# A change to a kernel

A Trainium2 kernel in raw Bass. Each change is traced through the code before it is run; then its result is given, and at the end why.

## The inputs

From the reference program:

~~~python
D_MODEL = 1024
BATCH = 1
SEQ = 512
DEPTH = 2
DEC_BATCH = 8
DEC_SEQ = 1
PAST_LEN = 256
PAGE_SIZE = 128
N_EVEN = (DEPTH + 1) // 2
N_ODD = DEPTH // 2
H_A = 4
DK_A = 64
DV_A = 2 * DK_A
Q_BLOCK = 128
H_B = 4
DK_B = 64
DV_B = 128
MLSTM_CHUNK = 128
GATE_CAP = 15.0
D_RNN = 1280
N_BLK = 5
BW = D_RNN // N_BLK
CONV_W = 4
LRU_C = 8.0
D_FF = -(-8 * D_MODEL // (3 * 256)) * 256
ALPHA = (2.0 * DEPTH) ** 0.25
BETA = (8.0 * DEPTH) ** -0.25
ALIBI_SLOPES = np.array([2.0 ** (-8.0 * (h + 1) / H_A) for h in range(H_A)], np.float32)
EVEN_SIZES = [H_A * 2 * DK_A, H_A * 2 * DK_A, H_A * DV_A, H_B * DK_B, H_B * DK_B, H_B * DV_B, H_B * DV_B, H_B, H_B]
EVEN_SPLITS = np.cumsum(EVEN_SIZES)[:-1].tolist()
P_EVEN = sum(EVEN_SIZES)
D_MIX_EVEN = H_A * DV_A + H_B * DV_B
kernel_name = "hybrid_diffattn_mlstm_rglru_decoder_step"
~~~

The reference program's inputs, by name, type and shape:

~~~text
x_prompt: float32 [1, 512, 1024]
x_sample: float32 [8, 1, 1024]
cache_k: float32 [1, 20, 128, 4, 2, 64]
cache_v: float32 [1, 20, 128, 4, 128]
state_C: float32 [1, 8, 4, 128, 64]
state_n: float32 [1, 8, 4, 64]
state_m: float32 [1, 8, 4]
state_h: float32 [1, 8, 1280]
state_conv: float32 [1, 8, 3, 1280]
page_table: int32 [8, 2]
c_prompt: float32 [1, 1024]
c_sample: float32 [8, 1024]
w_ada: float32 [2, 1024, 6144]
b_ada: float32 [2, 6144]
ln_g: float32 [2, 2, 1024]
ln_b: float32 [2, 2, 1024]
w_in_even: float32 [1, 1024, 3080]
w_out_even: float32 [1, 1024, 1024]
lam: float32 [1, 4, 64]
attn_norm_g: float32 [1, 128]
mlstm_norm_g: float32 [1, 4, 128]
b_i: float32 [1, 4]
b_f: float32 [1, 4]
w_in_odd: float32 [1, 1024, 2560]
w_out_odd: float32 [1, 1280, 1024]
conv_w: float32 [1, 4, 1280]
conv_b: float32 [1, 1280]
w_a: float32 [1, 5, 256, 256]
b_a: float32 [1, 1280]
w_x: float32 [1, 5, 256, 256]
b_x: float32 [1, 1280]
lru_lambda: float32 [1, 1280]
w_ffn_in: float32 [2, 1024, 5632]
w_ffn_out: float32 [2, 2816, 1024]
~~~

## The kernel

This version passes the check below. Parts that the changes do not touch are left out, as marked.

~~~python
from contextlib import ExitStack
import math
import numpy as np
import concourse.bass as bass
from concourse import mybir
F32 = mybir.dt.float32
F32R = mybir.dt.float32r
I32 = mybir.dt.int32
ACT = mybir.ActivationFunctionType
ALU = mybir.AluOpType
AX = mybir.AxisListType
P = 128
D = 1024
KD = D // P
# ... lines 15 to 35 left out
NRAW, NSPLIT, NGRP = 4, 2, 4
SLOT = 2048
# ... lines 38 to 78 left out
def plan():
# ... lines 80 to 85 left out
    def stage(name, n, k, m, uses):
        s = Stage(name, n, k, m, uses)
        s.c0, s.g0 = stage.c, one.g
        s.chunks = [s.c0 + c for c in range(n)]
        s.groups = [[s.g0 + c * uses + m for m in range(uses)] for c in range(n)]
# ... lines 91 to 100 left out
    st["ada0"].chunks[4:] = [5, 6, 7, 8]
    st["ein"].chunks[0] = st["ein"].c0 = 4
# ... lines 103 to 156 left out
        for hf in range(2):
# ... lines 158 to 161 left out
    for name, k, uses in (("oinx", 8, 2), ("wax", 4, 4), ("oing", 8, 2)):
        st[name] = Stage(name, 5, k, 256, uses)
        st[name].chunks, st[name].groups = [], []
        order.append(st[name])
    for name, c in MIX:
        s = st[name]
        s.chunks.append(stage.c)
# ... lines 169 to 171 left out
    for name in ("oinx", "wax", "oing"):
        st[name].c0, st[name].g0 = st[name].chunks[0], st[name].groups[0][0]
# ... lines 174 to 179 left out
def trunk(nc, a, o):
# ... lines 181 to 183 left out
    chunk_stage = {}
    for s in order:
        for c in s.chunks:
            chunk_stage[c] = s
    n_chunks = len(chunk_stage)
    def is_ada(c):
        return chunk_stage[c].name[:3] == "ada"
    split_seven = [st[f"fi{l}{hf}"].chunks[c] for l in range(2) for hf in range(2) for c in range(2 * (1 - hf), 11)]
    seven_index = {c: i for i, c in enumerate(split_seven)}
    split_chunks = [c for c in range(n_chunks) if not is_ada(c) and c not in seven_index]
# ... lines 194 to 200 left out
    slot_of, holder, held = {}, {}, [None, None]
    turn_of = 0
    for c in range(n_chunks):
        if c in seven_index:
            holder[c], held, turn_of = tuple(held), [c, c], 0
        elif c in split_index and c not in place:
            if c == st["oinx"].c0:
                turn_of = 0
            slot_of[c], holder[c] = turn_of, held[turn_of]
            held[turn_of] = c
            turn_of = 1 - turn_of
    def chunk_last_use(c):
        s = chunk_stage[c]
        return s.groups[s.chunks.index(c)][-1]
    def chunk_floats(c):
        s = chunk_stage[c]
        return s.k * s.m
    with ExitStack() as ctx:
        def sb(name, shape, dt=F32):
            return ctx.enter_context(nc.sbuf_tensor(name, shape, dt))
        def sem(name):
            return ctx.enter_context(nc.semaphore(name))
        raw = [sb(f"raw{i}", [P, SLOT]) for i in range(NRAW)]
        split_at = (nc.sbuf_base + 31) // 32 * 32
        whi = [sb(f"whi{i}", [P, SLOT], F32R) for i in range(NSPLIT)]
        wlo = [sb(f"wlo{i}", [P, SLOT], F32R) for i in range(NSPLIT)]
# ... lines 227 to 253 left out
        cF = nc.alloc_sbuf_tensor_at("cF", [P, KD, 32], F32, offset=base)
        OS = nc.alloc_sbuf_tensor_at("OS", [P, KR, 20], F32, offset=base)
        base += KD * 32 * 4
        smp = nc.alloc_sbuf_tensor_at("smp", [P, 20, NS], F32, offset=base)
        tS = nc.alloc_sbuf_tensor_at("tS", [P, 2, KR, NS], F32, offset=base)
        base += 20 * NS * 4
        def at(name, shape, off, dt=F32):
            return nc.alloc_sbuf_tensor_at(name, shape, dt, offset=base + off)
# ... lines 262 to 266 left out
        rstd = nc.alloc_sbuf_tensor_at("rstd", [P, 2, HT], F32, offset=CN0 + (C_MASK + 1624) * 4)
# ... lines 268 to 325 left out
        def slot(name, shape, i, off):
            return nc.alloc_sbuf_tensor_at(name, shape, F32, offset=split_at + 4 * (SLOT * i + off))
# ... lines 328 to 339 left out
        wbh = nc.alloc_sbuf_tensor_at("wbh", [P, 1408], F32R, offset=CN0 + C_MASK * 4)
        wbl = at("wbl", [P, 1408], O_L + 8 * HTB, F32R)
        wr = [[at(f"wr{i}{j}", [P, SLOT], off, F32R) for j, off in enumerate(offs)]
# ... lines 343 to 348 left out
        ts = [nc.alloc_sbuf_tensor_at("ts0", [P, 4, HT], F32, offset=CN0 + C_MASK * 4)]
        ts += [at(f"ts{i + 1}", [P, 4, HT], off * HTB) for i, off in enumerate((9, 2, 6))]
        tH = [at("tH0", [P, 4, HT], 22 * HTB, F32R), at("tH1", [P, 4, HT], O_L + 2 * HTB, F32R),
              nc.alloc_sbuf_tensor_at("tH2", [P, 4, HT], F32R, offset=CN0 + C_MASK * 4)]
# ... lines 353 to 359 stand in the diff
        YH = at("YH", [P, KR, 2, HT], 0, F32R)
        xc = at("xc", [P, KR, 2, HT], 10 * HTB)
        XL, YL = at("XL", [P, KR, 2, HT], 10 * HTB, F32R), at("YL", [P, KR, 2, HT], 10 * HTB, F32R)
# ... lines 363 to 367 left out
        gr = [nc.alloc_sbuf_tensor_at(f"gr{i}", [P, 2, HT], F32, offset=CN0 + C_MASK * 4 + i * HTB) for i in range(2)]
# ... lines 369 to 371 left out
        ytok = [at(f"ytok{i}", [P, D], i * 4096) for i in range(4)]
        ysamp = at("ysamp", [P, D], 16384)
        xsm = at("xsm", [P, KD, NS], O_L + 11 * HTB + 512)
        psum = [ctx.enter_context(nc.psum_tensor(f"ps{i}", [P, 2, 512], F32)) for i in range(NGRP)]
        raw_loaded = [sem(f"raw_loaded{i}") for i in range(NRAW)]
# ... lines 377 to 382 stand in the diff
        freed = [sem(f"psum_freed{i}") for i in range(NGRP)]
        consts_loaded, x_loaded, small_loaded = sem("consts_loaded"), sem("x_loaded"), sem("small_loaded")
# ... lines 385 to 434 left out
        def slot_free(eng, c, slot):
            before = holder[c] if c in slot_of else holder[c][slot]
            if before is None:
                return
            if before in seven_index and slot == 0:
                eng.wait_ge(product_filled, 5 * seven_index[before] + 4)
            else:
                wait_filled(eng, chunk_last_use(before))
        def block_free(eng, c, b):
            before = holder[c][b // 4]
            if before in seven_index and b < 5:
                eng.wait_ge(product_filled, 5 * seven_index[before] + b + 1)
            elif before in seven_index:
                wait_filled(eng, chunk_last_use(before) - (b == 5))
            else:
                slot_free(eng, c, b // 4)
# ... lines 451 to 457 stand in the diff
            if b == 1 or b == 2:
                return tH[b - 1][:, k], tL[b - 1][:, k]
# ... lines 460 to 465 left out
        def h_done(eng, k):
            s = st[f"fi{k // 22}{k // 11 % 2}"]
            g = s.g0 + 2 * (k % 11) + 1
            eng.wait_ge(freed[g % NGRP], g // NGRP + 1)
        def ff_buffers(s, c):
            if s.name[3] == "0" and c < 3:
                return silb0[c % 2], hb0[c % 2]
            return silb[c % 2], hb[c % 2]
        def in_u(c):
            return place.get(c) in ("u0", "u1")
        def weights(c):
            s = chunk_stage[c]
# ... lines 478 to 481 left out
        def u_pieces(c, hf):
            s = chunk_stage[c]
            n = s.k // 2
            r = raw[c % NRAW]
# ... lines 486 to 501 left out
        def settled(eng, s, n=1):
            landed[s] = landed.get(s, 0) + n
            eng.wait_ge(s, landed[s])
# ... lines 505 to 510 left out
        def weight_view(s):
            n = s.name
            if n[:3] == "ada":
                both = [a["w_ada"][l].rearrange("(e k p) (c m) -> c e p k m", e=2, p=P, m=512) for l in range(2)]
                named = [FIRST_BLOCKS[d] if d < FIRST else d for d in range(NBLK)]
                return [both[named[block_of(s, c)] // 12][named[block_of(s, c)] % 12][c % 2] for c in range(s.n)]
            if n == "ein":
                return a["w_in_even"][0][:, 0:E_COLS].rearrange("(k p) (c m) -> c p k m", p=P, m=256)
            if n == "eout":
                return a["w_out_even"][0].rearrange("(k p) (c m) -> c p k m", p=P, m=256)
            if n[:2] == "fi":
                l, hf = int(n[2]), int(n[3])
                v = a["w_ffn_in"][l].rearrange("(k p) (g c m) -> c p k g m", p=P, g=2, m=P)
                return v[hf * KH:(hf + 1) * KH]
            if n[:2] == "fo":
                l, hf = int(n[2]), int(n[3])
                return a["w_ffn_out"][l][hf * KH * P:(hf + 1) * KH * P].rearrange("(k p) (c m) -> c p k m", p=P, m=P)
            if n in ("oinx", "oing"):
                c0 = 0 if n == "oing" else DR
                return a["w_in_odd"][0][:, c0:c0 + DR].rearrange("(k p) (c m) -> c p k m", p=P, m=256)
            return a["w_out_odd"][0].rearrange("(k p) (c m) -> c p k m", p=P, m=P)
        N_SMALL = 15
        count = {}
        def raw_free(sp, gc, it=None):
            if gc < NRAW:
                return
            old = gc - NRAW
            step = 0 if it is None else it * NRAW
            if is_ada(old):
                t = chunk_stage[old]
                i = t.chunks.index(old)
# ... lines 542 to 546 left out
            elif old in seven_index:
                sp.wait_ge(seven_lo, 7 * seven_index[old] + 7)
# ... lines 549 to 551 left out
        def _(sp):
            def load(s, c, it=None):
                gc = s.chunks[c]
                slot = gc % NRAW
                raw_free(sp, gc, it)
                v = weight_view(s)
                if s.name[:2] == "fi":
                    src = v[bass.ds(c + it * NRAW, 1)].rearrange("a p k g m -> (a p) k g m") if it is not None else v[c]
                    dst = raw[slot][:].rearrange("p (k g m) -> p k g m", k=8, g=2)
                    for g in range(2):
                        sp.dma_start(dst[:, :, g], src[:, :, g]).then_inc(raw_loaded[slot], 16)
                else:
                    src = v[bass.ds(c + it * NRAW, 1)].rearrange("a p k m -> (a p) k m") if it is not None else v[c]
                    dst = raw[slot][:, 0:s.k * s.m].rearrange("p (k m) -> p k m", m=s.m)
                    kh = s.k // 2
                    sp.dma_start(dst[:, 0:kh], src[:, 0:kh]).then_inc(raw_loaded[slot], 16)
                    sp.dma_start(dst[:, kh:], src[:, kh:]).then_inc(raw_loaded[slot], 16)
            sp.dma_start(cn[:, 0:C_MASK], a["consts"][:, 0:C_MASK]).then_inc(consts_loaded, 16)
            sp.dma_start(xtok[:], a["x_prompt"][0].rearrange("(b p) d -> p b d", p=P)).then_inc(x_loaded, 16)
            for s in order:
                if s.name == "gate":
                    gc = s.c0
                    raw_free(sp, gc)
                    dst = raw[gc % NRAW][:, 0:64].rearrange("p (k g m) -> p k g m", k=8, g=2)
                    src = a["w_in_even"][0][:, E_COLS:E_COLS + 8].rearrange("(k p) (g m) -> p k g m", p=P, g=2)
                    for g in range(2):
                        sp.dma_start(dst[:, :, g], src[:, :, g]).then_inc(raw_loaded[gc % NRAW], 16)
# ... lines 579 to 581 left out
                if s.name == "oinx":
                    for name, c in MIX:
# ... lines 584 to 586 left out
                        gc = st[name].chunks[c]
                        raw_free(sp, gc)
                        dst = raw[gc % NRAW][:, 0:1024].rearrange("p (g k m) -> p g k m", g=2, m=256)
                        for g, w in enumerate(("w_a", "w_x")):
                            sp.dma_start(dst[:, g], a[w][0, c].rearrange("(k p) m -> p k m", p=P)).then_inc(raw_loaded[gc % NRAW], 16)
                    continue
                turn = s.c0 > 0 and is_ada(s.c0 - 1) != is_ada(s.c0)
                peel = NRAW + (s.name == "ein") if s.c0 == 0 or turn else 0
# ... lines 595 to 598 left out
                bodies = 0 if is_ada(s.c0) else (s.n - peel) // NRAW
                if bodies > 1:
                    with sp.Fori(0, bodies) as it:
                        for c in range(NRAW):
                            load(s, peel + c, it=it)
                    peel += bodies * NRAW
                for c in range(peel, s.n):
                    if s.c0 == 0 and c == NRAW:
# ... lines 607 to 625 left out
        use_gate = st["gate"].g0
        @block.gpsimd
        def _(pool):
# ... lines 629 to 787 left out
            def ln_center(r, hf):
                pool.wait_ge(mu_ready, 2 * r + hf + 1)
                for t in range(KD):
# ... lines 791 to 816 stand in the diff
                pool.tensor_tensor(gn[hf][:, :, HALF:HT], us[:, hf], bias, ALU.subtract).then_inc(gs_ready, 1)
                settled(pool, gs_ready)
            def token_sum(r, i):
                g0, g1 = gn[0][:], gn[1][:]
                if i == 0:
                    pool.wait_ge(n_ready, 16 * r + 12)
                    ins = pool.tensor_tensor(ts[0][:], g1[:, 0:4], g0[:, 0:4], ALU.subtract)
                elif i == 1:
                    pool.wait_ge(n_ready, 16 * r + 16)
                    wait_filled(pool, st[f"fi{r // 2}0"].g0 + 1)
                    ins = pool.tensor_tensor(ts[1][:], g1[:, 4:8], ts[0][:], ALU.subtract)
                elif i == 2:
                    wait_filled(pool, st[f"fi{r // 2}0"].g0 + 3)
                    ins = pool.tensor_tensor(ts[2][:], g1[:, 4:8], g1[:, 0:4], ALU.subtract)
                else:
                    ins = pool.tensor_tensor(ts[3][:], g0[:, 4:8], ts[1][:], ALU.subtract)
                ins.then_inc(t_sum, 1)
                settled(pool, t_sum)
            def ffn_sums(r):
                n0, n1 = st[f"fi{r // 2}0"].chunks, st[f"fi{r // 2}1"].chunks
                if r == 2:
                    pool.wait_ge(stored, 16 * stores[0])
# ... lines 839 to 862 stand in the diff
            for r in range(4):
                ln_sums(r)
                ln_center(r, 0)
                half_sums(r, 1)
                ln_center(r, 1)
                if r == 1:
# ... lines 869 to 872 left out
                    def low_xc(t):
                        pool.wait_ge(xch, t + 1)
                        pool.tensor_tensor(XL[:, t], xc[:, t], XH[:, t].bitcast(F32), ALU.subtract).then_inc(xcl, 1)
# ... lines 876 to 909 left out
                elif r < 3:
# ... lines 911 to 1102 left out
        def _(act):
            link = chain(act, act_step)
            def hi(c):
                if c >= n_chunks or is_ada(c):
                    return
                s = chunk_stage[c]
                act.wait_ge(raw_loaded[c % NRAW], 32 * (c // NRAW + 1))
# ... lines 1110 to 1112 left out
                elif where in ("u0", "bg", "u1"):
                    before = st["oing"] if s.name == "oout" else st["fi" + s.name[2:]]
                    wait_filled(act, chunk_last_use(before.chunks[-1]))
# ... lines 1116 to 1121 left out
                if where is not None:
                    f = chunk_floats(c)
                    nc.scalar.activation(flat(c)[0][:, 0:f], raw[c % NRAW][:, 0:f], ACT.Identity).then_inc(hi_done, 1)
# ... lines 1125 to 1127 left out
                slot_free(act, c, w)
                if s.name == "gate":
                    src = raw[c % NRAW][:, 0:64].rearrange("p (k g m) -> p k g m", k=8, g=2)
                    dst = whi[w][:, 0:1024].rearrange("p (k g m) -> p k g m", k=8, m=32)[:, :, 0:2, 0:4]
                    ins = nc.scalar.activation(dst, src, ACT.Identity)
                else:
                    f = chunk_floats(c)
                    ins = nc.scalar.activation(whi[w][:, 0:f], raw[c % NRAW][:, 0:f], ACT.Identity)
                ins.then_inc(hi_done, 1)
                settled(act, hi_done)
            def hi7(c, b):
# ... lines 1139 to 1146 stand in the diff
            act.dma_start(CR[1:9], a["c_sample"]).then_inc(c_loaded, 16)
            act.dma_start(BR[0:96], a["b_ada"].rearrange("l (r m) -> (l r) m", m=P)).then_inc(c_loaded, 16)
            act.dma_start(NR[0:1], a["attn_norm_g"]).then_inc(c_loaded, 16)
# ... lines 1150 to 1158 left out
            def split_u0():
                for t in range(KD):
                    if t == 2:
                        hi(st["ein"].chunks[0])
                    if t == 5:
                        hi(st["ein"].chunks[1])
# ... lines 1165 to 1204 left out
            def keep(r, t):
                act.wait_ge(kept_n, 8 * r + t + 1)
                nc.scalar.activation(xT[:, t], xT[:, t], ACT.Identity, scale=lnA[:, t, r:r + 1],
                                     bias=lnA[:, t, 4 + r:5 + r]).then_inc(x_ready, 1)
                settled(act, x_ready)
# ... lines 1210 to 1256 left out
            def silu_of(s, c, k):
                g = s.g0 + 2 * c
# ... lines 1259 to 1261 left out
                free(nc.scalar.activation(ff_buffers(s, c)[0][:], pT(g), ACT.Silu), g)
                act.wait_ge(freed[g % NGRP], g // NGRP + 1)
            def high_h(s, c, k):
                h_done(act, k)
                if k == 22:
                    act.wait_ge(stored, 16 * count["rows_stored"])
                nc.scalar.activation(HH[:, c], ff_buffers(s, c)[1][:], ACT.Identity).then_inc(hhi_ready, 1)
                settled(act, hhi_ready)
            def token_high(l, i):
# ... lines 1271 to 1275 left out
                elif i == 3:
                    wait_filled(act, st[f"fi{l}0"].g0 + 3)
# ... lines 1278 to 1285 left out
            def copy_product(s, c, k, j):
                i = seven_index[s.chunks[c]]
                g = s.g0 + 2 * c + 1
                act.wait_ge(product_filled, 5 * i + j + 1)
                sil, h = ff_buffers(s, c)
                if j == 0:
                    begin_y = s.g0 + 2 * c
                    act.wait_ge(freed[begin_y % NGRP], begin_y // NGRP)
                if j == 1:
                    act.wait_ge(hlo_ready, k - 1)
                    act.wait_ge(t_sum, 4 * (k // 22) + 4)
                if j == 2:
                    h_done(act, k - 2)
# ... lines 1299 to 1311 stand in the diff
            def ffn(l):
                for hf in range(2):
                    s = st[f"fi{l}{hf}"]
                    k0 = (2 * l + hf) * KH
                    ch = s.chunks
                    f0 = s.c0 + s.n
                    first = 0
                    if hf == 0:
                        if l == 0:
                            hi7(ch[2], 0)
                        silu_of(s, 0, k0)
                        if l == 1:
                            hi7(ch[2], 0)
                        hi7(ch[2], 1)
                        token_high(l, 0)
                        high_h(s, 0, k0)
                        silu_of(s, 1, k0 + 1)
                        token_high(l, 1)
                        hi7(ch[2], 2)
                        high_h(s, 1, k0 + 1)
                        hi7(ch[2], 3)
                        copy_product(s, 2, k0 + 2, 0)
                        copy_product(s, 2, k0 + 2, 1)
                        token_high(l, 2)
                        hi7(ch[2], 4)
                        copy_product(s, 2, k0 + 2, 2)
                        hi7(ch[2], 5)
                        hi7(ch[2], 6)
                        token_high(l, 3)
# ... lines 1341 to 1370 stand in the diff
                    for c in range(s.n):
                        if hf == 1 and 1 <= c < KD - 2:
                            squares(2 * l + 1, c - 1)
                        if hf == 1 and c < KD - 2 or hf == 0 and c < s.n - 2:
                            hi(s.c0 + c + 2)
                        elif hf == 0:
                            for b in range(4 * (c - s.n + 2), 7 if c == s.n - 1 else 4):
                                hi7(s.c0 + s.n, b)
# ... lines 1379 to 1389 left out
            for c in range(12):
                hi(st["ein"].chunks[1] + c + 1)
# ... lines 1392 to 1467 left out
            keep(1, 0)
            keep(1, 1)
# ... lines 1470 to 1476 left out
            keep(1, 2)
            keep(1, 3)
# ... lines 1479 to 1494 left out
            keep(1, 4)
            keep(1, 5)
# ... lines 1497 to 1523 left out
            keep(1, 6)
            keep(1, 7)
# ... lines 1526 to 1545 left out
        def middle_dve(dve, link, lo, block_rows, block_select, scale_and_shift, gate_plus_one):
# ... lines 1547 to 1569 left out
            link(v.tensor_tensor(x_f, x_f, rows[0:4, 2], ALU.subtract))
# ... lines 1571 to 1574 left out
            link(v.tensor_tensor(tok(rows[0:4, 4]), tok(rows[0:4, 0]), tok(rows[0:4, 3]), ALU.subtract))
# ... lines 1576 to 1683 left out
            def sample_gates():
# ... lines 1685 to 1687 left out
                link(v.tensor_tensor(sm8[0:NS, 16:20], ig, sm8[0:NS, 0:4], ALU.subtract))
                v.tensor_tensor(sm8[0:NS, 20:24], sm8[0:NS, 4:8], sm8[0:NS, 0:4], ALU.subtract).then_inc(dve_q, 1)
# ... lines 1690 to 1891 left out
            def low_mixed(i):
                t = MIXED[i]
                dve.wait_ge(mix_hi, i + 1)
                v.tensor_tensor(tok(ML[:, t]), tok(mxb[(i - (i > 3)) % 2]), tok(MH[:, t].bitcast(F32)), ALU.subtract).then_inc(mix_lo, 1)
# ... lines 1896 to 1926 left out
            v.tensor_tensor(samples(ML[:]), ms, samples(MH[:].bitcast(F32)), ALU.subtract).then_inc(mix_lo, 1)
# ... lines 1928 to 1936 left out
        def _(dve):
            link = chain(dve, dve_step)
            v = nc.vector
            def lo(c):
                if c >= n_chunks or is_ada(c):
                    return
                s = chunk_stage[c]
                w = split_index[c]
                dve.wait_ge(hi_done, w + 1)
                if in_u(c):
                    for src, high, low in u_pieces(c, int(place[c][1])):
                        ins = v.tensor_tensor(low, src, high.bitcast(F32), ALU.subtract)
# ... lines 1949 to 1951 left out
                if s.name == "gate":
                    src = raw[c % NRAW][:, 0:64].rearrange("p (k g m) -> p k g m", k=8, g=2)
                    vh = flat(c)[0][:, 0:1024].rearrange("p (k g m) -> p k g m", k=8, m=32)[:, :, 0:2, 0:4]
                    vl = flat(c)[1][:, 0:1024].rearrange("p (k g m) -> p k g m", k=8, m=32)[:, :, 0:2, 0:4]
                    ins = v.tensor_tensor(vl, src, vh.bitcast(F32), ALU.subtract)
                else:
                    f = chunk_floats(c)
                    wh, wl_ = flat(c)
                    ins = v.tensor_tensor(wl_[:, 0:f], raw[c % NRAW][:, 0:f], wh[:, 0:f].bitcast(F32), ALU.subtract)
                ins.then_inc(lo_done, 1)
                dve.wait_ge(lo_done, w + 1)
            def lo7(c, b):
                high, low = seven_block(b)
# ... lines 1965 to 1970 stand in the diff
            free(v.tensor_scalar(gA[:], ps(g)[:, 0, 96:97], 1.0 - LAM_INIT, None, ALU.mult), g)
            dve.wait_ge(freed[g % NGRP], g // NGRP + 1)
# ... lines 1973 to 1993 left out
            def decay_and_lambda():
# ... lines 1995 to 2009 left out
                link(v.tensor_tensor(lamr[0:1, 260:261], lamr[0:1, 259:260], lamr[0:1, 258:259], ALU.subtract))
# ... lines 2011 to 2033 left out
            def part(q, i):
                l, j = q // 2, q % 2
                return modT[l][:, (3 * j + i) * 8:(3 * j + i + 1) * 8]
            def gate_plus_one(l, j):
                gt = part(2 * l + j, 2)
                link(v.tensor_scalar(gt, gt, 1.0, None, ALU.add))
            def scale_and_shift(q):
                r = q - 1
                link(v.tensor_scalar(G9[:, q], part(q, 1), 1.0, None, ALU.add))
                if r >= 0:
# ... lines 2044 to 2046 left out
                    link(v.tensor_tensor(B9[:, q], B9[:, q], part(q, 0), ALU.add))
                    link(v.tensor_tensor(G9[:, q], G9[:, q], lg, ALU.mult))
            setup_dve()
            def first_scale_and_shift(i):
# ... lines 2051 to 2055 left out
                link(v.tensor_scalar(G9[:, 0, t], part(0, 1)[:, t], 1.0, None, ALU.add))
                link(v.tensor_copy(B9[:, 0, t], part(0, 0)[:, t]))
            def make_u0():
                def low(t):
                    dve.wait_ge(uhi_ready, t + 1)
                    v.tensor_tensor(UL[:, t], ub[t % 2][:], UH[:, t].bitcast(F32), ALU.subtract).then_inc(ulo_ready, 1)
                    settled(dve, ulo_ready)
                for t in range(KD):
# ... lines 2064 to 2068 left out
                    if t == 2:
                        lo(st["ein"].chunks[0])
# ... lines 2071 to 2078 left out
                lo(st["ein"].chunks[1])
# ... lines 2080 to 2095 left out
            def half_residual(r, hf, i):
                t = KD - 3 + i
                g = ends[r].g0 + t
# ... lines 2099 to 2113 left out
            def ln_variance(r, hf):
                g = use[("ln", r, hf)]
                dve.wait_ge(musq_ready, 2 * r + hf + 1)
                free(v.tensor_tensor(tv[:, hf], ps(g)[:, 1, 0:HT], tv[:, hf], ALU.subtract), g)
# ... lines 2118 to 2120 left out
                link(v.tensor_tensor(xT[:, :, hf, HALF:HT], xT[:, :, hf, HALF:HT],
                                     mu[:, hf, HALF:HT].unsqueeze(1).broadcast_to([P, KD, HS]), ALU.subtract))
# ... lines 2123 to 2137 left out
            def low_sample(r, hf):
                dve.wait_ge(us_hi, 2 * r + hf + 1)
                v.tensor_tensor(UL[:, :, hf, HALF:HT], us[:, hf], UH[:, :, hf, HALF:HT].bitcast(F32), ALU.subtract).then_inc(us_lo, 1)
# ... lines 2141 to 2149 left out
            def low_tokens(r, hf, t):
                dve.wait_ge(uhi_ready, 8 + 16 * r + 8 * hf + t + 1)
                v.scalar_tensor_tensor(UL[:, t, hf, 0:HALF], gn_of(r, hf)[:, t, 0:HALF], B9[:, r + 1, t, 0:1], UH[:, t, hf, 0:HALF].bitcast(F32),
                                       ALU.add, ALU.subtract).then_inc(ulo_ready, 1)
# ... lines 2154 to 2188 left out
            def gated_h(s, c, k):
                g = s.g0 + 2 * c + 1
                sil, h = ff_buffers(s, c)
                wait_filled(dve, g)
                dve.wait_ge(freed[(g - 1) % NGRP], (g - 1) // NGRP + 1)
                free(v.tensor_tensor(h[:], pT(g), sil[:], ALU.mult), g)
                dve.wait_ge(freed[g % NGRP], g // NGRP + 1)
            def low_h(s, c, k):
                dve.wait_ge(hhi_ready, k + 1)
                v.tensor_tensor(HL[:, c], ff_buffers(s, c)[1][:], HH[:, c].bitcast(F32), ALU.subtract).then_inc(hlo_ready, 1)
                settled(dve, hlo_ready)
            def token_low(l, i):
                if i in (0, 3):
                    low, high = (tL[0][:], tH[0][:]) if i == 0 else (UL[:, 0:4, 1], UH[:, 0:4, 1])
                    dve.wait_ge(t_hi, 10 * l + (1 if i == 0 else 10))
                    v.tensor_tensor(low, ts[i][:], high.bitcast(F32), ALU.subtract).then_inc(t_lo, 1)
                    settled(dve, t_lo)
                else:
                    for k in range(4):
# ... lines 2208 to 2210 left out
                        v.scalar_tensor_tensor(low, ts[i][:, k], bias, high.bitcast(F32), ALU.add, ALU.subtract).then_inc(t_lo, 1)
                        settled(dve, t_lo)
            def add12(s, c):
                i = seven_index[s.chunks[c]]
                x = ff_buffers(s, c)[0][:, 1]
                dve.wait_ge(product_filled, 5 * i + 4)
                dve.wait_ge(copied, 3 * i + 3)
                v.tensor_tensor(x, ps(s.g0 + 2 * c + 1)[:, 1, 0:HT], x, ALU.add).then_inc(pre_ready, 1)
                settled(dve, pre_ready)
            def add22(s, c):
                i = seven_index[s.chunks[c]]
                x = ff_buffers(s, c)[1][:, 1]
                dve.wait_ge(product_filled, 5 * i + 5)
                v.tensor_tensor(x, ps(s.g0 + 2 * c + 1)[:, 0, 0:HT], x, ALU.add).then_inc(u3_used, 1)
                settled(dve, u3_used)
            def gated_first(s, c):
                sil, h = ff_buffers(s, c)
                dve.wait_ge(silu_ready, seven_index[s.chunks[c]] + 1)
                link(v.tensor_tensor(h[:, 1], h[:, 1], sil[:, 1], ALU.mult))
            def gated_second(s, c):
                g = s.g0 + 2 * c + 1
                sil, h = ff_buffers(s, c)
                wait_filled(dve, g)
                dve.wait_ge(freed[(g - 1) % NGRP], (g - 1) // NGRP + 1)
                free(v.tensor_tensor(h[:, 0], ps(g)[:, 0, 0:HT], sil[:, 0], ALU.mult), g)
                dve.wait_ge(freed[g % NGRP], g // NGRP + 1)
            def ffn(l):
                for hf in range(2):
                    s = st[f"fi{l}{hf}"]
                    k0 = (2 * l + hf) * KH
                    ch = s.chunks
                    f0 = s.c0 + s.n
                    first = 0
                    if hf == 0:
                        if l == 0:
                            lo7(ch[2], 0)
                        gated_h(s, 0, k0)
# ... lines 2248 to 2258 stand in the diff
                        lo7(ch[2], 4)
                        lo7(ch[2], 5)
                        lo7(ch[2], 6)
                        token_low(l, 3)
                        add12(s, 2)
# ... lines 2264 to 2270 stand in the diff
                        first = 3
                    for c in range(first, s.n):
                        k = k0 + c
                        n = ch[c + 1] if c + 1 < s.n else None
                        if c > 0:
# ... lines 2276 to 2294 stand in the diff
                    gated_second(s, s.n - 1)
                    low_h(s, s.n - 1, k0 + s.n - 1)
                    lo(f0 + 1)
# ... lines 2298 to 2300 left out
                    for c in range(s.n if hf == 0 else s.n - 3):
                        residual(2 * l + 1, c, s.g0 + c, hf == 1)
                        if hf == 1 or c < s.n - 2:
                            lo(s.c0 + c + 2)
# ... lines 2305 to 2310 stand in the diff
            def conv_history():
                link(v.tensor_tensor(tS[:, 0], OT[:, :, 0:24:3], per_tile(32), ALU.mult))
                for j in range(1, 3):
# ... lines 2314 to 2318 left out
            for c in range(s.n):
                for m in range(2):
                    t, g = 2 * c + m, s.g0 + 2 * c + m
# ... lines 2322 to 2328 left out
                lo(s.chunks[1] + c + 1)
# ... lines 2330 to 2336 left out
            for t in range(KD - 3):
                residual(0, t, s.g0 + t, True)
# ... lines 2339 to 2380 left out
            def low_y(t):
                dve.wait_ge(yhi_ready, t + 1)
                v.tensor_tensor(YL[:, t], xc[:, t], YH[:, t].bitcast(F32), ALU.subtract).then_inc(ylo_ready, 1)
# ... lines 2384 to 2454 left out
            for c in range(s.n - 3):
                residual(2, c, s.g0 + c, True)
# ... lines 2457 to 2727 left out
        def _(pe):
            T = nc.tensor
            def begin(g, it=None, per=0):
                if g >= NGRP:
                    pe.wait_ge(freed[g % NGRP], g // NGRP if it is None else g // NGRP + it * per)
            def done(ins, n=1):
                ins.then_inc(filled, n)
            def products(s, c, xh, xl, it=None, tiles=None):
                w = split_index[s.chunks[c]]
                pe.wait_ge(lo_done, w + 1 if it is None else w + 1 + it * NRAW)
                wh, wl_ = weights(s.chunks[c])
                for m in range(s.uses if tiles is None else tiles):
                    g = s.groups[c][m]
                    begin(g, it, s.uses * NRAW // NGRP)
                    for k in range(s.k):
                        for wt, x in ((wh, xh), (wh, xl), (wl_, xh)):
                            for hf in range(2):
                                ins = T.matmul(ps(g)[:, hf, 0:HT], wt(k, m), x[:, k, hf], start=(k == 0 and wt is wh and x is xh),
                                               stop=(k == s.k - 1 and wt is wl_))
                    done(ins)
            def three(g, w, k, m, x, hf, s):
                wh, wl_ = w
                xh, xl = x
                for wt, xt in ((wh, xh), (wh, xl), (wl_, xh)):
                    ins = T.matmul(ps(g)[:, hf, 0:HT], wt(k, m), xt[:, k, hf], start=(k == 0 and wt is wh and xt is xh),
                                   stop=(k == s.k - 1 and wt is wl_), skip_group_check=True)
                return ins
            def first_k_ordered(s, xh, xl, ready, n_ready, count=True, between=None):
                wh, wl_ = weights(s.c0)
                for m in range(s.uses):
                    begin(s.g0 + m)
# ... lines 2759 to 2761 left out
                for i, k in enumerate(ks):
                    if i == 4 and between is not None:
                        between()
                    pe.wait_ge(ready, max(4, i + 2) if mixer else n_ready + k + 1)
                    for m in range(s.uses):
                        g = s.g0 + m
                        for w, x in ((wh, xh), (wh, xl), (wl_, xh)):
                            for hf in range(2):
                                ins = T.matmul(ps(g)[:, hf, 0:HT], w(k, m), x[:, k, hf],
                                               start=(i == 0 and w is wh and x is xh), stop=(i == s.k - 1 and w is wl_))
# ... lines 2772 to 2860 left out
            def seven_products(s, c, it=None, tokens_new=None):
# ... lines 2862 to 2865 left out
                for b in range(7):
# ... lines 2867 to 2874 left out
                    pe.wait_ge(seven_lo, 7 * i + b + 1 + later(14))
# ... lines 2876 to 2929 left out
            def block_products(d):
# ... lines 2931 to 2933 left out
                for e in range(2):
                    gc = s.chunks[2 * (d - (0 if d < FIRST else FIRST)) + e]
                    pe.wait_ge(raw_loaded[gc % NRAW], 32 * (gc // NRAW + 1))
# ... lines 2937 to 2976 left out
            for name, b in MIX[2:]:
# ... lines 2978 to 2981 left out
                pe.wait_ge(lo_done, split_index[s.chunks[b]] + 1)
# ... lines 2983 to 3040 left out
    arrays, ins = {}, {}
# ... lines 3042 to 3044 left out
        ins[name] = nc.dram_tensor(f"in_{name}", arr.shape, mybir.dt.from_np(arr.dtype), kind="ExternalInput").ap()
# ... lines 3046 to 3049 left out
~~~

## The check

Each version is built for the chip and then run in the instruction-level simulator with its race detector on. The run must end, and the outputs must be finite and agree with the reference within bounds. A version can fail by a data race, a semaphore race, a deadlock, NaN or inf, wrong values, a read of memory that it has not written, or a refusal by the build. The simulator fills memory that was never written with NaN and refuses most reads of bytes that still belong to an earlier tile. The race detector takes semaphore waits and drains, with what follows from them, as order. Queue order serves between TensorE's matmuls and transposes, except in the row-tile case below; on another engine it does not order a compute instruction's write after an earlier compute instruction's read, whatever the distance. It also counts as data races, when nothing orders them, two engines on one PSUM bank and 32-partition quadrant, reads included; two matmuls from different row tiles of one tiling mode into one bank and quadrant; and two Pool instructions in which different Q7 cores both read or both write the same 16 partitions, the cores being counted from each operand's start partition. A wait on an engine's compute instruction covers its earlier compute instructions. Most reads of SBUF or PSUM bytes last written under another tensor's name are refused, padding included.

## Change 1, to the kernel above

~~~diff
--- before.py
+++ after.py
@@ -353,7 +353,6 @@
         tL = [at("tL0", [P, 4, HT], O_L, F32R), at("tL1", [P, 4, HT], O_L + 4 * HTB, F32R)]
         tL2 = [at("tL20", [P, 2, HT], O_L + 6 * HTB, F32R),
                nc.alloc_sbuf_tensor_at("tL21", [P, 2, HT], F32R, offset=CN0 + C_MASK * 4 + 2 * HTB)]
-        wsum = nc.alloc_sbuf_tensor_at("wsum", [P, 4, P], F32, offset=split_at + 4 * (SLOT + 1536))
         db = sml[:, 28:32]
         xr = at("xr", [P, KR, 2 * HT], 0)
         rT, qT = at("rT", [P, KR, 2, HT], 0), at("qT", [P, KR, 2, HT], 0)
@@ -377,6 +376,7 @@
         hi_done, lo_done = sem("hi_done"), sem("lo_done")
         seven_hi, seven_lo, wsum_ready = sem("seven_hi"), sem("seven_lo"), sem("weight_sums_ready")
         product_filled, copied, u3_used, pre_ready = sem("product_filled"), sem("product_copied"), sem("u3_used"), sem("pre_ready")
+        wdiff_ready = sem("weight_differences_ready")
         silu_ready = sem("silu_of_sums")
         gs_ready, t_sum, t_hi, t_lo = sem("gn_samples"), sem("token_sums"), sem("token_sums_hi"), sem("token_sums_lo")
         filled = sem("psum_filled")
@@ -451,7 +451,7 @@
         def seven_source(c, b):
             r = raw[c % NRAW][:].rearrange("p (k g m) -> p k g m", k=8, g=2)
             a11, a12, a21, a22 = r[:, 0:4, 0], r[:, 4:8, 0], r[:, 0:4, 1], r[:, 4:8, 1]
-            return (a11, wsum[:], a11, wsum[:], a21, a12, a22)[b]
+            return (a11, a21, a21, a11, a21, a12, a22)[b]
         def seven_block(b):
             return [x[b // 4][:, (b % 4) * 512:(b % 4 + 1) * 512].rearrange("p (k m) -> p k m", m=P) for x in (whi, wlo)]
         def token_block(b, k):
@@ -791,26 +791,12 @@
                     x = xT[:, t, hf, 0:HALF]
                     pool.tensor_tensor(x, x, mu[:, hf, 0:HALF], ALU.subtract).then_inc(d_ready, 1)
                     settled(pool, d_ready)
-            def weight_sum(n, part):
+            def weight_sum(n):
                 i = seven_index[n]
-                a11, a12, a21, a22 = (seven_source(n, b) for b in (0, 5, 4, 6))
-                if part == 0:
-                    pool.wait_ge(raw_loaded[n % NRAW], 32 * (n // NRAW + 1))
-                    if holder[n][1] not in seven_index:
-                        slot_free(pool, n, 1)
-                    if i >= 1:
-                        pool.wait_ge(seven_lo, 7 * i - 3)
-                    ins = pool.tensor_tensor(wsum[:], a21, a22, ALU.add)
-                elif part == 1:
-                    ins = pool.tensor_tensor(a21, a11, a21, ALU.subtract)
-                elif part == 2:
-                    pool.wait_ge(seven_lo, 7 * i + 1)
-                    ins = pool.tensor_tensor(a11, wsum[:], a11, ALU.subtract)
-                else:
-                    pool.wait_ge(seven_lo, 7 * i + 2)
-                    ins = pool.tensor_tensor(wsum[:], a12, a11, ALU.subtract)
-                ins.then_inc(wsum_ready, 1)
-                settled(pool, wsum_ready)
+                s = chunk_stage[n]
+                pool.wait_ge(raw_loaded[n % NRAW], 32 * (n // NRAW + 1))
+                pool.dma_start(seven_source(n, 1), weight_view(s)[s.chunks.index(n)][:, 4:8, 1],
+                               accum_op=ALU.add).then_inc(wsum_ready, 16)
             def gn_samples(r, hf):
                 pool.wait_ge(us_ready, 2 * r + hf + 1)
                 bias = B9[:, r + 1, :, 0:1].broadcast_to([P, KD, HS])
@@ -839,24 +825,21 @@
                 gn_samples(r, 0)
                 gn_samples(r, 1)
                 link(pool.tensor_tensor(db, B9[:, r + 1, 4:8, 0], B9[:, r + 1, 0:4, 0], ALU.subtract))
-                weight_sum(n0[2], 0)
-                weight_sum(n0[2], 1)
+                weight_sum(n0[2])
+                weight_sum(n0[3])
                 token_sum(r, 0)
                 token_sum(r, 1)
-                weight_sum(n0[2], 2)
-                weight_sum(n0[2], 3)
                 token_sum(r, 2)
                 token_sum(r, 3)
                 pool.wait_ge(us_lo, 2 * r + 2)
                 pool.wait_ge(rstd_ready, 2 * r + 2)
                 pool.wait_ge(ulo_ready, 8 + 16 * (r + 1))
                 for t in range(KD):
-                    for part in range(4):
-                        weight_sum(n0[3 + t], part)
+                    if t < KD - 1:
+                        weight_sum(n0[4 + t])
                     keep_normalized(t)
                 for n in n1:
-                    for part in range(4):
-                        weight_sum(n, part)
+                    weight_sum(n)
             def keep_normalized(t):
                 pool.tensor_tensor(xT[:, t], xT[:, t], rstd[:], ALU.mult).then_inc(kept_n, 1)
                 settled(pool, kept_n)
@@ -1139,8 +1122,10 @@
                 i = seven_index[c]
                 act.wait_ge(raw_loaded[c % NRAW], 32 * (c // NRAW + 1))
                 block_free(act, c, b)
-                if 1 <= b <= 4:
-                    act.wait_ge(wsum_ready, 4 * i + (1, 3, 4, 2)[b - 1])
+                if b == 1:
+                    act.wait_ge(wsum_ready, 16 * (i + 1))
+                if 2 <= b <= 4:
+                    act.wait_ge(wdiff_ready, 3 * i + b - 1)
                 nc.scalar.activation(seven_block(b)[0], seven_source(c, b), ACT.Identity).then_inc(seven_hi, 1)
                 settled(act, seven_hi)
             act.dma_start(CR[0:1], a["c_prompt"]).then_inc(c_loaded, 16)
@@ -1299,13 +1284,15 @@
                 dst, src = ((ps(g - 1)[:, 0, 0:HT], 0), (h[:, 1], 1), (sil[:, 1], 0))[j]
                 nc.scalar.activation(dst, ps(g)[:, src, 0:HT], ACT.Identity).then_inc(copied, 1)
                 settled(act, copied)
-            def silu_sums(s, c):
+            def silu_first(s, c):
                 i = seven_index[s.chunks[c]]
-                g = s.g0 + 2 * c
                 sil = ff_buffers(s, c)[0]
                 act.wait_ge(pre_ready, i + 1)
                 nc.scalar.activation(sil[:, 1], sil[:, 1], ACT.Silu).then_inc(silu_ready, 1)
                 settled(act, silu_ready)
+            def silu_second(s, c):
+                g = s.g0 + 2 * c
+                sil = ff_buffers(s, c)[0]
                 wait_filled(act, g)
                 free(nc.scalar.activation(sil[:, 0], ps(g)[:, 0, 0:HT], ACT.Silu), g)
                 act.wait_ge(freed[g % NGRP], g // NGRP + 1)
@@ -1341,30 +1328,35 @@
                         for b in range(5):
                             hi7(ch[3], b)
                         hi7(ch[3], 5)
-                        silu_sums(s, 2)
+                        silu_first(s, 2)
+                        silu_second(s, 2)
                         first = 3
                     for c in range(first, s.n):
                         k = k0 + c
                         n = ch[c + 1] if c + 1 < s.n else None
-                        copy_product(s, c, k, 0)
                         if c > 0:
                             hi7(ch[c], 6)
+                            high_h(s, c - 1, k - 1)
+                        copy_product(s, c, k, 0)
                         if n is not None:
                             hi7(n, 0)
                         copy_product(s, c, k, 1)
                         if n is not None:
                             hi7(n, 1)
                         copy_product(s, c, k, 2)
-                        if c > 0:
-                            high_h(s, c - 1, k - 1)
+                        if hf == 0:
+                            keep(2 * l, c - 3)
                         if n is not None:
-                            for b in range(2, 6):
-                                hi7(n, b)
+                            hi7(n, 2)
+                            hi7(n, 3)
                         else:
                             hi(f0)
-                        if hf == 0:
-                            keep(2 * l, c - 3)
-                        silu_sums(s, c)
+                        silu_first(s, c)
+                        if n is not None:
+                            hi7(n, 4)
+                        silu_second(s, c)
+                        if n is not None:
+                            hi7(n, 5)
                     high_h(s, s.n - 1, k0 + s.n - 1)
                     hi(f0 + 1)
                     s = st[f"fo{l}{hf}"]
@@ -1965,6 +1957,16 @@
                 dve.wait_ge(seven_hi, 7 * seven_index[c] + b + 1)
                 v.tensor_tensor(low, seven_source(c, b), high.bitcast(F32), ALU.subtract).then_inc(seven_lo, 1)
                 settled(dve, seven_lo)
+            def difference(c, j):
+                a11, a12, a21, a22 = (seven_source(c, b) for b in (0, 5, 4, 6))
+                if j == 0:
+                    ins = v.tensor_tensor(a21, a21, a11, ALU.subtract)
+                elif j == 1:
+                    ins = v.tensor_tensor(a11, a12, a21, ALU.subtract)
+                else:
+                    ins = v.tensor_tensor(a21, a22, a21, ALU.subtract)
+                ins.then_inc(wdiff_ready, 1)
+                settled(dve, wdiff_ready)
             g = use["tb"]
             wait_filled(dve, g)
             link(v.tensor_copy(bT[:], ps(g)[:, 0, 0:101]))
@@ -2248,11 +2250,14 @@
                         if l == 1:
                             lo7(ch[2], 0)
                         lo7(ch[2], 1)
+                        difference(ch[2], 0)
+                        difference(ch[2], 1)
                         token_low(l, 0)
                         low_h(s, 0, k0)
                         gated_h(s, 1, k0 + 1)
                         token_low(l, 1)
                         lo7(ch[2], 2)
+                        difference(ch[2], 2)
                         low_h(s, 1, k0 + 1)
                         lo7(ch[2], 3)
                         token_low(l, 2)
@@ -2264,7 +2269,10 @@
                         add22(s, 2)
                         lo7(ch[3], 0)
                         lo7(ch[3], 1)
+                        difference(ch[3], 0)
+                        difference(ch[3], 1)
                         lo7(ch[3], 2)
+                        difference(ch[3], 2)
                         lo7(ch[3], 3)
                         gated_first(s, 2)
                         lo7(ch[3], 4)
@@ -2276,19 +2284,21 @@
                             gated_second(s, c - 1)
                             lo7(ch[c], 5)
                             lo7(ch[c], 6)
+                            low_h(s, c - 1, k - 1)
                         if n is not None:
                             lo7(n, 0)
                             lo7(n, 1)
+                            difference(n, 0)
+                            difference(n, 1)
                         add12(s, c)
-                        if c > 0:
-                            low_h(s, c - 1, k - 1)
+                        if n is not None:
+                            lo7(n, 2)
                         add22(s, c)
                         if n is not None:
-                            lo7(n, 2)
+                            difference(n, 2)
+                            lo7(n, 3)
                         else:
                             lo(f0)
-                        if n is not None:
-                            lo7(n, 3)
                         gated_first(s, c)
                         if n is not None:
                             lo7(n, 4)
@@ -2305,6 +2315,11 @@
                         else:
                             for b in range(4 * (c - s.n + 2), 7 if c == s.n - 1 else 4):
                                 lo7(s.c0 + s.n, b)
+                                if b == 1:
+                                    difference(s.c0 + s.n, 0)
+                                    difference(s.c0 + s.n, 1)
+                                if b == 2:
+                                    difference(s.c0 + s.n, 2)
                 ln_round(2 * l + 1)
             def per_tile(col, n=NS):
                 return OT[:, :, col:col + 1].broadcast_to([P, KR, n])
~~~

### Trace

1. Hunks in order.
 - The `wsum` tensor goes.
 - Semaphore `wdiff_ready` is added.
 - `seven_source` now returns a11, a21, a21, a11, a21, a12, a22.
 - Pool's `weight_sum` loses its four parts. It becomes one accumulating `pool.dma_start` into a21 of the raw slot, with +16 on `wsum_ready`.
 - `ffn_sums` issues it for n0[2], n0[3], n0[4+t] for t<7, then all of n1.
 - `hi7` waits `wsum_ready` for b=1 and `wdiff_ready` for b=2..4.
 - `silu_sums` splits into `silu_first` and `silu_second`, and the ACT loop is reordered.
 - DVE gains `difference(c, j)`, called in the prologue, the main loop and the `fo` loop.

2. Algebra. Write the loaded blocks as A11, A12, A21, A22.
 - Old: b1 = A21+A22, b2 = A21+A22−A11, b3 = A12−b2, b4 = A11−A21.
 - New: the DMA makes a21 = A21+A22, which is b1. `difference` 0 gives a21−a11 = b2. `difference` 1 gives a11 = a12−a21 = b3. `difference` 2 gives a21 = a22−a21 = A22−(A21+A22−A11) = A11−A21 = b4.
 - All seven sources match up to rounding.

3. DMA operands. `weight_view(s)[idx]` for an fi stage is p k g m, and `[:, 4:8, 1]` is [128, 4, 128], equal to A22. The destination `r[:, 0:4, 1]` is [128, 4, 128] in F32. Partitions are in dim 0, the last dim is a contiguous 512 bytes, and no element is named twice. The Trainium skill's DMA page ties accumulation to SWDGE, and the issuer is Pool, so the operand is legal.

4. Is the slot loaded before the accumulate? `pool.wait_ge(raw_loaded[n % NRAW], 32 * (n // NRAW + 1))` demands both 16s of this fill. The next fill waits in `raw_free` for `seven_lo >= 7*i+7`, so the count cannot run on before this chunk is used. The load side is ordered.

5. In-place hazards between ACT and DVE.
 - `difference(c,0)` overwrites a21 after `lo7(c,1)`, which waited `seven_hi >= 7i+2`, so ACT's read of a21 is over. `settled` closes DVE's own read.
 - `difference(c,1)` overwrites a11, whose readers were hi7 0, lo7 0 and difference 0, each settled.
 - `difference(c,2)` overwrites a21 after `lo7(c,2)`, and a21's read in difference 1 is settled.
 - `hi7` b=2,3,4 waits 3i+1, 3i+2, 3i+3, which are exactly the DVE increments. All come from one engine in order.

6. Coverage of `wdiff_ready`. Indices are fi00 c=2..10 → 0..8, fi01 c=0..10 → 9..19, fi10 → 20..28, fi11 → 29..39.
 - Prologue: i=0 (ch[2]) and i=1 (ch[3]).
 - Main loop c=3: n=ch[4], i=2. At c=9, n=ch[10], i=8. At c=10, n is None.
 - `fo` loop: c=s.n-2 runs b=0..3 with all three differences, for ch[0] of hf=1, i=9.
 - hf=1, c=0..9 gives i=10..19. None is missed, and the total is 120.

7. Could the new ACT order deadlock? Body c=3 of fi00, i=1, next chunk i=2.
 - ACT: hi7(3,6), high_h(2), copy 0, hi7(n,0), copy 1, hi7(n,1), copy 2, keep(0), hi7(n,2), hi7(n,3), silu_first, hi7(n,4), silu_second, hi7(n,5).
 - DVE: gated_second(2), lo7(3,5), lo7(3,6), low_h(2), lo7(n,0), lo7(n,1), differences 0 and 1, add12, lo7(n,2), add22, difference 2, lo7(n,3), gated_first, lo7(n,4).
 - high_h(2) needs gated_second(2), which is earlier on DVE. low_h(2) needs high_h(2), which ACT issues before copy 0.
 - hi7(n,2) needs difference 0, behind hi7(n,1) only. hi7(n,3) needs difference 1. silu_first needs add12, which needs copy 2. hi7(n,4) needs difference 2 after add22, which does not need silu. No cycle shows in the printed lines; the PE body is left out.
 - The last trip c=10 uses `hi(f0)` and `lo(f0)`, and hi comes before silu_first. This too is free.

8. Pool progress. keep(2l, c-3) needs keep_normalized(t), which sits behind weight_sum(n0[4+t]), that is, behind the load of n0[4+t]. Its slot is freed by n0[t], processed bodies earlier: at c=3 n0[0] is finished, and at c=9 (t=6) n0[6] is. It proceeds.

9. Removed waits. Part 0's `slot_free(pool, n, 1)` and `seven_lo` waits guarded `wsum` inside whi[1], which is no longer written by Pool. token_sum 1 and 2 keep their own `wait_filled`, and token_sum 0 keeps `n_ready`. Earlier owners of the ts[0] bytes lie mostly in left-out lines. The printed part gives no reader that depended on the lost wait.

10. What does the wait on `wsum_ready` prove? The increment is `.then_inc(wsum_ready, 16)` on a DMA, and no `settled` follows it; the old text had `settled(pool, wsum_ready)`. The calls are
`weight_sum(n0[2])` then `weight_sum(n0[3])`.
Between them stands only `raw_loaded` of the second slot. SP fills that slot without needing the first accumulate, since the old holder of n0[3]'s slot is four chunks back. So both DMAs can be in flight with `wsum_ready` at 0. ACT, in hi7(ch[2],1), waits for `16 * (0 + 1)` = 16. The increments of DMA 0 and DMA 1 both feed that count.

11. Does queue order rescue it? The DMA page states that completion is not FIFO per issuing engine, that two DMAs on one queue are not ordered, and that two DMAs in flight on one semaphore let a wait for 16·(k+1) pass before DMA k has landed. It asks for one semaphore per in-flight slot. `raw_loaded` is kept per slot in this kernel; `wsum_ready` is a single semaphore.

12. Is there another order between DMA 0 and DMA 1? DMA 1 would need to follow hi7(ch[2],1) through raw reuse. n0[3] sits in a different slot, and its load waits on chunk n0[3]−4, never on n0[2]. No edge exists.
 - Middle trip: n0[6]'s slot waits for n0[2], not n0[5], so DMAs for n0[5] and n0[6] can overlap as well.
 - n1 loop: up to four loaded slots can have accumulates in flight, with the same fault. Only chunks four apart are ordered.

13. Consequence. ACT may read a21 before the accumulate lands, which is also a data race on a21. The direct form is a wait that DMA 1's increments can meet in DMA 0's place. In a simulated run the first DMA may finish first and values stay right, so this is visible to the detector rather than to the output comparison.

14. Weighing. Algebra, indices, in-place differences and engine order hold. The one fault found is the shared `wsum_ready` with overlapping Pool DMAs, met first at hi7 of ch[2], b=1. The forecast is a semaphore race. The remaining doubt is whether the detector counts same-queue DMA increments as ordered.

Verdict before the run: it fails with a semaphore race (chance of passing: 27 in 100).

### Result

The version failed with a semaphore race.

~~~text
SemaphoreRace: Activation (I-2755) waits for semaphore $108 weight_sums_ready >= 16, which can be met by Pool (I-1411) (incremented it to 16) and also by Pool (I-1413) (incremented it to 32): on hardware the wait may pass after either.
~~~

## Trying a fix

Step 10 found it. Semaphore $108 `wsum_ready`: Activation I-2755 waits for 16, while Pool's I-1411 and I-1413 are both in flight. Pool must wait for each accumulate's 16 before issuing the next; one line in `weight_sum` covers the prologue, the `t` loop and `n1`.

~~~diff
--- before.py
+++ after.py
@@ -798,4 +798,5 @@
                 pool.dma_start(seven_source(n, 1), weight_view(s)[s.chunks.index(n)][:, 4:8, 1],
                                accum_op=ALU.add).then_inc(wsum_ready, 16)
+                settled(pool, wsum_ready, 16)
             def gn_samples(r, hf):
                 pool.wait_ge(us_ready, 2 * r + hf + 1)
~~~

`settled` raises its expected count by 16 per call, reaching 16 * (i + 1) because the calls follow `seven_index` order. Each later increment then follows those that ACT's wait counted. The new Pool wait depends only on a DMA already issued, so no cycle arises. No memory is added. The remaining risk is a second fault hidden by the first: an order that the deleted `slot_free` or `seven_lo` waits gave to `token_sum`, or the reordered ACT and DVE bodies against left-out PE lines. Chance of passing: 69 in 100.

The patched version passed the check.

The run confirms that waiting for each accumulate before issuing the next closes the race; the patched version was not run on a chip. The patch cures the fault but adds more order than needed: it gives up the overlap of accumulates in different raw slots. "Pool must wait" is too strong, since a semaphore for each raw slot would also separate the counts. The forecast's risk about `token_sum` and the PE lines guessed at left-out text.

## Why change 1 failed

The rule is on the Trainium skill's DMA page: DMAs on one queue may finish out of order, so a later one's increments can fill a shared count. Among DMA increments, one that a wait did not count is safe only if ordered after that wait or after the increments it counted. Before the change, the increments came from Pool's compute instructions, and a wait on one of those covers the earlier ones. A chip would be harmed too: ACT could split a21 before the sum has landed (not run).

The trace in hindsight. The forecast before the run was right, by the real cause. Steps 10 and 11 decided it.

Step 12 is false in "Only chunks four apart are ordered". Within a stage, chunks more than four apart are ordered as well: the accumulate for chunk n+5 needs the refill after n+1 has reached its seventh `seven_lo`, and DVE finishes n before that. Distances 1 to 3 are the unordered ones.

The result settles the doubt of step 14: the detector does not count increments of two DMAs issued by Pool as ordered by the queue alone. Step 7 left the PE body open and step 9 the earlier owners of the `ts[0]` bytes, both on left-out lines; the patched version passed with those lines unchanged, though its added Pool waits were in place. The data race of step 13 was not reported separately.

To carry over. When several DMAs increment one semaphore, as when a DMA replaces a compute instruction that was waited for, check for each wait whether a DMA that it does not count is ordered after the wait or after the increments that it counts. If it is ordered after neither, add one of these orders, let the wait count that DMA too, or give each in-flight slot its own semaphore and keep the same rule when the slot is reused.
